# A change to a kernel

A Trainium2 kernel in Tile. Each change is traced through the code before it is run; then its result is given, and at the end why.

## The inputs

From the reference program:

~~~python
D_MODEL = 2048
BATCH = 1
SEQ = 512
DEPTH = 1
CHUNK = 64
PLE_DIM = 256
EPS = 1e-6
A_HEADS = 8
A_HEAD_DIM = 128
A_WIDTH = A_HEADS * A_HEAD_DIM
IDX_HEADS = 16
IDX_DIM = 64
TOPK_MAX = 256
R_HEADS = 8
R_KEY_DIM = 128
R_VAL_DIM = 128
R_WIDTH = R_HEADS * R_VAL_DIM
ROPE_BASE = 10000.0
N_BUCKETS = 32
MAX_DISTANCE = 128
SPLITS = (A_WIDTH, A_WIDTH, A_WIDTH, A_WIDTH,
          IDX_HEADS * IDX_DIM, IDX_DIM, IDX_HEADS,
          R_HEADS * R_KEY_DIM, R_HEADS * R_KEY_DIM,
          R_WIDTH, R_WIDTH,
          D_MODEL, D_MODEL)
IN_WIDTH = int(sum(SPLITS))
SPLIT_POINTS = tuple(int(s) for s in np.cumsum(SPLITS)[:-1])
kernel_name = 'hybrid_dsa_retention_gated_block'
_drawn_inputs = setup_inputs
def setup_inputs(seed: int = 0) -> dict:
    key = jax.random.key(seed)
    ks = jax.random.split(key, 14)
    f32 = jnp.float32
    x = jax.random.normal(ks[0], (BATCH, SEQ, D_MODEL), f32)
    p = jax.random.normal(ks[1], (DEPTH, BATCH, SEQ, PLE_DIM), f32)
    offsets = jax.random.randint(ks[2], (BATCH, 1), 0, 64) * CHUNK
    positions = (offsets + jnp.arange(SEQ)[None, :]).astype(jnp.int32)
    w_in = jax.random.normal(ks[3], (DEPTH, D_MODEL, IN_WIDTH), f32) * D_MODEL ** -0.5
    norm_gain = 1.0 + 0.02 * jax.random.normal(ks[4], (DEPTH, D_MODEL), f32)
    w_a_out = jax.random.normal(ks[5], (DEPTH, A_WIDTH, D_MODEL), f32) * A_WIDTH ** -0.5
    w_b_out = jax.random.normal(ks[6], (DEPTH, R_WIDTH, D_MODEL), f32) * R_WIDTH ** -0.5
    w_o = jax.random.normal(ks[7], (DEPTH, D_MODEL, D_MODEL), f32) * D_MODEL ** -0.5
    ret_gn_gain = 1.0 + 0.02 * jax.random.normal(ks[8], (DEPTH, R_WIDTH), f32)
    w_ple = jax.random.normal(ks[9], (DEPTH, PLE_DIM, D_MODEL), f32) * PLE_DIM ** -0.5
    w_ple_gate = jax.random.normal(ks[10], (DEPTH, D_MODEL, D_MODEL), f32) * D_MODEL ** -0.5
    rel_bias = 0.5 * jax.random.normal(ks[11], (N_BUCKETS, A_HEADS), f32)
    final_gain = 1.0 + 0.02 * jax.random.normal(ks[12], (D_MODEL,), f32)
    return {'x': x, 'p': p, 'positions': positions, 'w_in': w_in, 'norm_gain': norm_gain,
            'w_a_out': w_a_out, 'w_b_out': w_b_out, 'w_o': w_o, 'ret_gn_gain': ret_gn_gain,
            'w_ple': w_ple, 'w_ple_gate': w_ple_gate, 'rel_bias': rel_bias,
            'final_gain': final_gain}
def setup_inputs(seed=0):
    import zlib
    import numpy as np
    out = dict(_drawn_inputs(seed))
    spreads = {}
    factors = {'norm_gain': 4.383, 'ret_gn_gain': 8.0, 'rel_bias': 3.247, 'final_gain': 2.908}
    for name, (base, spread) in spreads.items():
        noise = np.random.default_rng([zlib.crc32(name.encode()), seed]).standard_normal(out[name].shape)
        drawn = base * np.exp(spread * noise) if base else spread * noise
        out[name] = __import__('jax').numpy.asarray(drawn.astype(out[name].dtype))
    for name, factor in factors.items():
        out[name] = (out[name] * factor).astype(out[name].dtype)
    return out
~~~

## The kernel

This version passes the check below. Parts that the changes do not touch are left out, as marked.

~~~python
import collections
import contextlib
import heapq
import math
import concourse.bass as bass
import concourse.tile as tile
from concourse import mybir
F32 = mybir.dt.float32
F32R = mybir.dt.float32r
BF = mybir.dt.bfloat16
I32 = mybir.dt.int32
AF = mybir.ActivationFunctionType
OP = mybir.AluOpType
L = 512
# ... lines 15 to 19 left out
NEG = -1e30
TOFF = [0, 128, 384, 768]
# ... lines 22 to 29 left out
def block_kernel(tc, xT, pT, posb, posq, w_in, w_v, w_ik, w_a, w_b, w_o, w_ple, w_gate,
                 w_gt, w_pt, fgb, tab, gains, cst, dec, out, out_a, out_b):
    nc = tc.nc
    pe, dve, act, pool, sp = nc.tensor, nc.vector, nc.scalar, nc.gpsimd, nc.sync
    with contextlib.ExitStack() as ctx:
        cp = ctx.enter_context(tc.tile_pool(name="consts", bufs=1))
        up = ctx.enter_context(tc.tile_pool(name="slots", bufs=U_BUFS))
        bp = ctx.enter_context(tc.tile_pool(name="big", bufs=BIG_BUFS))
        wp = ctx.enter_context(tc.tile_pool(name="weights", bufs=W_BUFS))
        sm = ctx.enter_context(tc.tile_pool(name="small", bufs=8))
        pp = ctx.enter_context(tc.tile_pool(name="psum", bufs=8, space=bass.MemoryType.PSUM))
        dp = ctx.enter_context(tc.tile_pool(name="dram", bufs=1, space=bass.MemoryType.DRAM))
        if MANUAL:
            ctx.enter_context(tc.manual_schedule())
        def U(name, dt=F32):
            return up.tile([128, L], dt, name=name, tag="u")
        def B(name, dt=F32):
            return bp.tile([128, 1280], dt, name=name, tag="b")
        def P(name):
            return pp.tile([128, L], F32, name=name, tag="p")
# ... lines 50 to 58 left out
        state = {"raw": 0, "split": 0, "rate": BG_RATE}
        in_raws = set()
        def raw(src, k0, nk, cols, plus=None):
            raws.append((src, k0, nk, cols, plus))
            return len(raws) - 1
        def block(src, chunks, cols=128):
            ids, k0 = [], 0
            for nk in chunks:
                ids.append(len(units))
                units.append((raw(src, k0, nk, cols), None, nk, cols))
                k0 += nk
            return ids
        def block_pair(s1, s2):
            b11, b12, b21, b22 = (s1, 0), (s2, 0), (s1, 8), (s2, 8)
            first = len(units)
            t = raw(*b12, 8, 128, b22)
            w11, w21, w22 = (raw(*b, 8, 128) for b in (b11, b21, b22))
            for r, plus in ((t, b11), (w11, b12), (w21, None), (w22, None), (t, w21), (t, None), (w11, None)):
                units.append((r, plus, 8, 128))
            return list(range(first, first + 7))
        def view(t, nk, cols):
            return t.rearrange("p a c -> p (a c)")[:, 0:nk * cols].rearrange("p (a c) -> p a c", c=cols)
        def add_block(r, b):
            src, k0 = b
            pool.dma_start(out=raw_tiles[r], in_=src[:, k0:k0 + 8, :], accum_op=OP.add)
        def load_to(n):
            need = max((u[0] for u in units[:n]), default=-1) + 1
            while state["raw"] < need:
                i = state["raw"]
                src, k0, nk, cols, plus = raws[i]
                if nk * cols <= L and i < 4:
                    t = U("wraw4").rearrange("p (a c) -> p a c", c=128)
                else:
                    t = wp.tile([128, 8, 128], F32, name="wraw", tag="wraw", bufs=RAW_BUFS)
                sp.dma_start(view(t, nk, cols), src[:, k0:k0 + nk, :])
                raw_tiles[i] = t
                if plus is not None:
                    add_block(i, plus)
                state["raw"] += 1
        def split_to(n):
            while state["split"] < min(n, len(units)):
                i = state["split"]
# ... lines 101 to 105 left out
                if i in in_raws:
                    t = wp.tile([128, 2, 512], F32R, name="whl", tag="wraw", bufs=RAW_BUFS)
                    h, l = t[:, 0:1], t[:, 1:2]
                elif nk * cols == L:
                    h, l = (U(n, F32R).rearrange("p (a c) -> p a c", c=cols) for n in ("wh4", "wl4"))
                else:
                    h, l = (view(wp.tile([128, 8, 128], F32R, name=n, tag=n), nk, cols) for n in ("wh", "wl"))
                act.activation(h, raw, AF.Copy)
                def rest(r=r, plus=plus, l=l, raw=raw, h=h):
                    if unfinished.pop(r, None) is None:
# ... lines 116 to 119 left out
                    elif plus is not None:
                        add_block(r, plus)
                unfinished[r] = rest
                later(1, rest)
                loaded[i] = (h, l)
                state["split"] += 1
        todo = collections.deque()
# ... lines 127 to 129 left out
        def later(n, f):
            if n <= 0:
                return f()
            tick[1] += 1
            heapq.heappush(soon, (tick[0] + n, tick[1], f))
        def step():
# ... lines 136 to 138 left out
            f = todo.popleft() if todo else None
            if f is not None:
# ... lines 141 to 143 left out
        def drain():
            while todo or soon:
                step()
        def ksteps(ids):
            return [(i, k) for i in ids for k in range(units[i][2])]
        def gemms(jobs, ahead=None, order=None, each=None):
            pss = [P(j[4]) for j in jobs]
            seqs = [ksteps(j[0]) for j in jobs]
            late = order is not None
            order = order or range(len(seqs[0]))
            for s in order:
                for ps, seq, (_, w, parts, c, _) in zip(pss, seqs, jobs):
                    i, k = seq[s]
                    if k == 0:
                        split_to(i + (ahead or AHEAD) - (late and s > 0))
# ... lines 159 to 162 left out
                    pe.matmul(o, h[:, k, w], a, start=(s == order[0]), stop=False)
                    pe.matmul(o, h[:, k, w], b, start=False, stop=False)
                    pe.matmul(o, l[:, k, w], a, start=False, stop=(s == order[-1]))
                    step()
                if each is not None:
                    each(s)
            return pss
        ALL = slice(0, L)
        def gemm(ids, parts, name, c=ALL, order=None):
# ... lines 172 to 182 stand in the diff
                f(t, x, y)
                done(t[:, LO], t[:, HI], i, c)
            def last():
                copy("e3", p)
                out(dve.tensor_sub, p, E["pv"], 1, HI)
                out(dve.tensor_add, r, E["e3"], 1, LO)
            after = {
                0: lambda: copy("pv", v),
                1: lambda: copy("e1", p),
                2: lambda: out(dve.tensor_sub, q, E["e1"], 0, LO),
                4: lambda: copy("e2", p),
                5: lambda: out(dve.tensor_sub, v, E["e2"], 0, HI),
                6: last,
            }
            banks = (v, p, q, r, p, v, p)
            runs = [(n, range(8), True) for n in range(7)]
            if late:
                runs[0:2] = [(n, range(7), False) for n in (0, 1)] + [(n, (7,), True) for n in (0, 1)]
            count = 0
            for n, ks, end in runs:
                i, o = ids[n], banks[n]
                if ks[0] == 0:
                    split_to(i + AHEAD - (late and n == 1))
                    load_to(i + AHEAD + LOADS)
                parts = (1, 0) if n in (4, 6) else (0, 1)
                for part in parts:
                    w, c = loaded[i][part], (ALL, LO)[part]
                    for k in ks:
                        pe.matmul(o[:, c], w[:, k], X[PRODUCTS[n]][k][:, c], start=(n < 4 and part == 0 and k == 0),
                                  stop=(part == parts[1] and k == 7), skip_group_check=True)
                        count += 1
                        if count % 2 == 0:
# ... lines 215 to 220 stand in the diff
            def parts(n, k, src, sign=1.0):
                t = U(name + n, F32R)
                act.activation(t[:, LO], src, AF.Copy, scale=sign)
                if sign > 0:
# ... lines 225 to 234 stand in the diff
                dve.tensor_sub(t2[:, LO], x[:, LO], x[:, HI])
                dve.tensor_sub(t1[:, LO], x[:, HI], y[:, HI])
                dve.tensor_sub(t1[:, HI], x[:, LO], t1[:, LO])
                dve.tensor_sub(t2[:, HI], y[:, LO], t1[:, HI])
            def one(k, i):
                if i == 0:
                    parts("a11", k, lo(k)[:, LO], -1.0)
                    parts("a12", k, hi(k)[:, LO])
                elif i == 1:
                    sums(k)
                    parts("s3", k, T[k][1][:, LO])
                elif i == 2:
                    parts("s1", k, T[k][0][:, LO])
                    parts("s2", k, T[k][0][:, HI])
                else:
                    parts("s4", k, T.pop(k)[1][:, HI])
                    parts("a22", k, hi(k)[:, HI])
            return X, one
        X_STEPS = 4
        K8 = (8, 8)
        col = lambda g, m: w_in[g + m]
        AQ, AK, AZ, IQ, RQ, RK, RZ, GA, GB = 0, 8, 16, 24, 32, 40, 48, 56, 72
        u_ik = block(w_ik, (2, 2, 4, 4, 4), 208)
        u_iq = [None] + [block(col(IQ, m), K8) for m in range(1, 8)]
        u_rv, u_av = ([block(w_v[i], (2,) * 8, 512) for i in g] for g in ((0, 1), (2, 3)))
        u_r, u_g = [], []
        for h in range(NH):
            u_r.append(block_pair(col(RQ, h), col(RK, h)))
            for n in (2 * h, 2 * h + 1):
                g, m = ((GB, 2 * n), (GA, 2 * n - 16))[n >= 8]
                u_g.append(block_pair(col(g, m), col(g, m + 1)))
        u_rz = [block_pair(col(RZ, m), col(RZ, m + 1)) for m in range(0, NH, 2)]
        u_qk = [block_pair(col(AQ, h), col(AK, h)) for h in range(NH)]
        u_az = [block_pair(col(AZ, h), col(AZ, h + 1)) for h in range(0, NH, 2)]
        u_wb = [block(w_b[m], (8,)) for m in range(16)]
        PAIRED = [m + 8 * i for m in range(8) for i in range(2)]
# ... lines 271 to 277 stand in the diff
        sp.dma_start(g_sb, gains)
        ng, fg, gn = g_sb[:, 0:16], g_sb[:, 16:32], g_sb[:, 32:40]
        xs = []
        for k in range(KT):
            if k in (1, 2, 4, 8, 12):
                load_to(state["raw"] + 1)
            if k < 10:
                t = U("xk")
                sp.dma_start(t, xT[:, k, :])
                xs.append(t)
            elif k % 2 == 0:
                t = B("xk2")
                sp.dma_start(t[:, 0:1024].rearrange("p (a c) -> p a c", a=2), xT[:, k:k + 2, :])
                xs += [t[:, 0:512], t[:, 512:1024]]
        cs = cp.tile([128, 130], F32, name="cs")
        ident, invf, halfpi = cs[:, 0:128], cs[:, 128:129], cs[:, 129:130]
# ... lines 294 to 312 stand in the diff
        wact = cp.tile([128, 16], F32, name="wact")
        act.activation(wact, mhalf, AF.Copy)
        ps_w = P("ps_warm")
        for i in range(WARM):
            pe.matmul(ps_w, warm[:, 0:128], warm, start=(i == 0), stop=(i == WARM - 1))
        def x_split(k):
            h = U("hh", F32R)
            l = U("hl", F32R)
            act.activation(h, xs[k], AF.Copy, scale=ng[:, k:k + 1])
            dve.scalar_tensor_tensor(l, xs[k], ng[:, k:k + 1], h.bitcast(F32), op0=OP.mult, op1=OP.subtract)
            hparts.append((h, l))
        def rstd_nat(name, ts=range(NT)):
            ps = P("ps_ms")
            for t in ts:
                pe.matmul(ps[:, t:t + 1], acc[0][:, tok(t)], ones[:, 0:1], start=True, stop=True)
            r = cp.tile([128, NT], F32, name=name)
# ... lines 329 to 332 left out
        def bcast(r, name, ts=range(NT)):
# ... lines 334 to 338 left out
            act.activation(o[:, c], ps[:, c], AF.Copy)
# ... lines 340 to 346 left out
        sp.dma_start(cs, cst)
        sp.dma_start(pos_i, posb)
        sp.dma_start(posq_i, posq)
        sp.dma_start(tb, tab)
        for k in range(2, KT):
            todo.append(lambda k=k: x_split(k))
            if k in (4, 5):
                todo.append(None)
            if k == 11:
                todo.extend([None] * 5)
        for k in range(KT):
            todo.extend([lambda k=k: rms_acc(xs[k], k), None])
        ps_ikw, ps_iq0 = gemms([(u_ik, slice(0, 80), hparts, ALL, "ps_ikw"),
                                (u_ik, slice(80, 208), hparts, slice(128, L), "ps_iq")], 2)
        def iq_split(ps):
            ta = U("ta", F32R)
            tz = U("tz", F32R)
            act.activation(ta[0:64, 128:], ps[0:64, 128:], AF.Copy)
            act.activation(tz[64:128, 128:], ps[64:128, 128:], AF.Copy)
# ... lines 366 to 368 left out
        R = {}
        kraw = U("kraw")
        act.activation(kraw[:80, :], ps_ikw[:80, :], AF.Copy)
        ix = iq_split(ps_iq0)
        def f_sum():
            dve.tensor_add(acc[0], acc[0], acc[1])
        def f_rnat():
            R["nat"] = rstd_nat("r_nat")
            acc[0] = acc[1] = None
            r2w = cp.tile([128, NT], F32, name="r2w")
            dve.tensor_mul(r2w, R["nat"], R["nat"])
            dve.tensor_scalar(r2w, r2w, 2.0 ** -5, None, op0=OP.mult)
            R["r2w"] = r2w
        wq = cp.tile([128, NT, 16], F32, name="wq")
        def f_keys1():
# ... lines 384 to 389 left out
            for t in range(NT):
                c = slice(128 * t, 128 * t + 64)
                dve.tensor_scalar(kn[:, c], ps[:, c], R["nat"][:, t:t + 1], None, op0=OP.mult)
                dve.tensor_scalar(wq[:, t, :], ps[:, 128 * t + 64:128 * t + 80], R["r2w"][:, t:t + 1], None,
# ... lines 394 to 399 left out
            R["k"] = kn, kmv, krs
        def f_keys2():
            kn, kmv, krs = R["k"]
# ... lines 403 to 408 left out
            R["kd"] = kd
        def f_keys3():
            ps = P("ps_kT")
            for t in range(NT):
                pe.transpose(ps[:, tok(t)], R["kd"][:, tok(t)], ident)
            ikh = U("ikh", F32R)
            ikl = U("ikl", F32R)
            act.activation(ikh, ps, AF.Copy)
            dve.tensor_sub(ikl, ps, ikh.bitcast(F32))
            R["ik"] = ikh, ikl
        relf = U("relf")
        thr = cp.tile([128, 128], F32, name="thr")
        d3 = cp.tile([128, 3, 32], BF, name="d3")
        def f_bcast():
            R["b"] = bcast(R["nat"], "r_b")[0]
        def f_pos():
            rel_i = U("rel_i", I32)
            pool.tensor_tensor(rel_i, pos_i, pos_i[:, 0:1].to_broadcast([128, L]), op=OP.subtract)
# ... lines 427 to 430 left out
            dl = cp.tile([128, 32], F32, name="dl")
# ... lines 432 to 436 left out
        def f_rope1():
# ... lines 438 to 443 left out
            R["ang"], R["kk"] = ang, kk
        def f_turns(i):
            ang = R["ang"]
            for c in (PI_A, PI_B, PI_C, PI_D)[2 * i:2 * i + 2]:
                dve.scalar_tensor_tensor(ang, R["kk"], -c, ang, op0=OP.mult, op1=OP.add)
            if i:
                dve.tensor_scalar(ang, ang, PI_CLAMP, -PI_CLAMP, op0=OP.min, op1=OP.max)
        def f_rope2():
            ang = R["ang"]
# ... lines 453 to 456 left out
            act.activation(ct, ang, AF.Sin, scale=-1.0, bias=halfpi)
            dve.tensor_scalar(st[0:64, :], st[0:64, :], -1.0, None, op0=OP.mult)
            R["ct"], R["st"] = ct, st
        N3 = [None] * 3
        todo.extend(N3 * 3 + [f_sum] + N3 * 3 + [f_rnat] + N3 * 3 + [f_bcast, None, f_keys1] + N3 * 3 + [f_keys2] + N3 * 2 + [f_keys3] + N3 * 2)
        later(80, f_pos)
        later(96, f_rope1)
        later(104, lambda: f_turns(0))
        later(112, lambda: f_turns(1))
        later(120, f_rope2)
        def index_score(n, lhsT, t):
            ikh, ikl = R["ik"]
# ... lines 469 to 473 left out
            rl = U("relu")
            act.activation(rl[:, :ln], ps[:, :ln], AF.Relu)
            if n == 0 and t == 1:
                R["isc"] = B("isc")
            a = R["isc"][:, IOFF[t]:IOFF[t] + ln]
            if n == 0:
                dve.tensor_scalar(a, rl[:, :ln], wq[:, t, n:n + 1], None, op0=OP.mult)
            else:
                dve.scalar_tensor_tensor(a, rl[:, :ln], wq[:, t, n:n + 1], a, op0=OP.mult, op1=OP.add)
        def index_tile(m, ix):
            todo.extend(N3)
            for s in range(2):
                for t in range(1, NT):
                    todo.append(lambda s=s, t=t: index_score(2 * m + s, ix[s], t))
        index_tile(0, ix)
# ... lines 489 to 496 stand in the diff
            dve.memset(mneg[:, 0:128], 0.0)
            dve.memset(mneg[0:64, 64:128], NEG)
        todo.append(f_masks)
        state["rate"] = BG_RATES[0]
        def topk_round(t, last):
            a = R["isc"][:, IOFF[t]:IOFF[t] + 128 * (t + 1)]
            m8 = S("m8", 8)
# ... lines 504 to 516 stand in the diff
            t, gs = b
            ln = 128 * (t + 1)
            if i == 0:
                bias_e[b] = bp.tile([128, 2560], BF, name="mk", tag="b")
            q = 4 * gs[i // 4] + i % 4
            dve.tensor_scalar(bias_e[b][:, ln * i:ln * i + ln], relf[:, :ln], thr[:, q:q + 1], None, op0=OP.is_ge)
        def bias_mm(b):
# ... lines 524 to 534 left out
        def bias_out(b, ps):
# ... lines 536 to 538 left out
            act.activation(e[:, :ln * len(gs)], ps[:, :ln * len(gs)], AF.Copy)
            for n, g in enumerate(gs):
                dst = bass.AP(tensor=scr.tensor, offset=scr.offset + 16 * (g % 8) * 1280 + TOFF[t],
                              ap=[[1280, 16], [128 * 1280, NH], [1, ln]])
                later(4 * n, lambda dst=dst, n=n: act.dma_start(dst, e[:, ln * n:ln * n + ln]))
# ... lines 544 to 546 left out
        hd = dp.tile([56, 128, L], F32, name="hd")
        x_at = {(n, k): hd[8 * i + k] for i, n in enumerate(PRODUCTS) for k in range(8)}
        xn = {}
        def xn_load(k):
            for i in (k, k + 8):
                xn[i] = U("xn")
                sp.dma_start(xn[i], xT[:, i, :])
        def xn_norm(k):
            for i in (k, k + 8):
                dve.scalar_tensor_tensor(xn[i], xn[i], ng[:, i:i + 1], R["b"], op0=OP.mult, op1=OP.mult)
        _, h_step = combos(lambda k: xn[k], lambda k: xn[k + 8], "h", lambda n, k: x_at[n, k])
        bg.append(lambda: xn_load(0))
        for k in range(8):
            if k < 7:
                bg.append(lambda k=k: xn_load(k + 1))
            bg.append(lambda k=k: xn_norm(k))
            bg.extend([lambda k=k, i=i: h_step(k, i) for i in range(X_STEPS)])
        for r in range(16):
            for t in range(1, NT):
                bg.append(lambda r=r, t=t: topk_round(t, r == 15))
        bg.append(mask_store)
        banks = [(t, tuple(range(8 * t + g, 8 * t + g + n))) for t, n in enumerate((4, 2, 1, 1)) for g in range(0, 8, n)]
        for n in range(0, len(banks), 2):
            two = banks[n:n + 2]
            bg.extend([lambda b=b, i=i: bias_mask(b, i) for b in two for i in range(4 * len(b[1]))])
            bg.append(lambda two=two: later(6, lambda: bias_banks(two)))
        def split(src, name, lag=0):
            h = U(name + "h", F32R)
            l = U(name + "l", F32R)
            later(lag, lambda: act.activation(h, src, AF.Copy))
            later(lag and lag + 1, lambda: dve.tensor_sub(l, src, h.bitcast(F32)))
            return h, l
# ... lines 579 to 582 left out
        def values(ids, name, each=lambda s: None):
            pss = [P("ps_vn") for _ in range(NT)]
            seq = ksteps(ids)
            for s, (i, k) in enumerate(seq):
# ... lines 587 to 596 left out
                each(s)
            return pss
        def normal(ps, name, t, dt=F32):
            v = U(name, dt)
            act.activation(v, ps, AF.Copy, scale=R["nat"][:, t:t + 1])
            return v
        yd, bd, zd, qd, kd = (dp.tile([NH, 128, L], F32, name=n) for n in ("yd", "bd", "zd", "qd", "kd"))
        vd = dp.tile([2, 7, 128, L], F32, name="vd")
        rd = dp.tile([2, NT, 128, L], F32, name="rd")
        def retention(h):
# ... lines 607 to 609 left out
            sp.dma_start(dect[:, 0:257], dec[:, h, :])
            sp.dma_start(rv.rearrange("p (t c) -> p t c", t=NT), rd[h // 4, :, :, hc].rearrange("t p c -> p t c"))
            ct, st = R["ct"], R["st"]
            E = {}
            def rotate(i, o):
                E[i] = o
                b = U("rb")
                act.activation(b[0:64, :], o[64:128, :], AF.Copy)
                act.activation(b[64:128, :], o[0:64, :], AF.Copy)
                later(3, lambda: dve.tensor_mul(o, o, ct))
                later(5, lambda: dve.tensor_mul(b, b, st))
                later(7, lambda: dve.tensor_add(o, o, b))
                if i:
                    for n, f in steps:
                        later(n, f)
# ... lines 625 to 637 left out
            def turn(src, n):
                ps = P("ps_t")
                for t in range(n):
                    pe.transpose(ps[:, tok(t)], src[:, tok(t)], ident)
                return ps[:, 0:128 * n]
            def keys(i):
                if i == 0:
                    E["pk"] = turn(E[1], 3)
                else:
                    E["kn"] = U("kn")
                    act.activation(E["kn"][:, 0:384], E["pk"], AF.Copy, scale=dect[:, 256:257])
            def states(i):
# ... lines 650 to 653 left out
                elif i == 1:
                    E["s"] = U("state")
                    act.activation(E["s"][:, 0:128], E["ps"][:, 0:128], AF.Copy)
# ... lines 657 to 679 left out
            def scale():
# ... lines 681 to 683 left out
                    dve.tensor_scalar(yn[:, tok(t)], E["py"][:, tok(t)], mv[:, 2 * t:2 * t + 1], rs[:, t:t + 1],
                                      op0=OP.subtract, op1=OP.mult)
# ... lines 686 to 725 left out
        def gate_pair(ids, finish):
            t = B("go")
            outs = [t[:, 0:512], t[:, 512:1024]]
            have = [0, 0]
            def done(c0, c1, i, q):
                o = outs[i]
                dve.tensor_add(o[:, q], c0, c1)
                have[i] += 1
                if have[i] == 2:
                    later(1, lambda: finish(i, o))
            gemm_pair(ids, Xh, done)
        def to(dst, func):
# ... lines 738 to 766 left out
        def attention_head(h):
# ... lines 768 to 771 left out
            def loads():
                for n, d in (("aq", qd), ("ak", kd)):
                    E[n] = U(n)
                    sp.dma_start(E[n], d[h])
                E["bm"] = B("bm")
                sp.dma_start(E["bm"], scr[h])
            def mask():
                pool.dma_start(out=E["bm"], in_=mnd, accum_op=OP.add)
            def values_load():
                if h % 4 == 0:
                    av[:] = [U("av", F32R) for _ in range(6)] + [U("av3")]
                    for i, t in enumerate(av):
                        sp.dma_start(t.bitcast(F32) if i < 6 else t, vd[h // 4, i])
                E["v"] = av[0:6:2], av[1:6:2], av[6]
            def parts(n):
                E[n + "s"] = split(E[n], n)
            def logits(t):
# ... lines 789 to 794 left out
                lg = E["bm"][:, TOFF[t]:TOFF[t] + ln]
                dve.tensor_tensor_reduce(out=lg, in0=ps[:, :ln], in1=lg, scale=1.0, scalar=-3e38,
                                         op0=OP.add, op1=OP.max, accum_out=mx[:, t:t + 1])
            def exps():
                nm = S("nm", 4)
                dve.tensor_scalar(nm, mx, -1.0, None, op0=OP.mult)
                for t in range(NT):
                    lg = E["bm"][:, TOFF[t]:TOFF[t] + 128 * (t + 1)]
                    act.activation(lg, lg, AF.Exp, bias=nm[:, t:t + 1], accum_out=sums[:, t:t + 1])
            def normalize():
                ri = S("ri", 4)
                dve.reciprocal(ri, sums)
                for t in range(NT):
                    lg = E["bm"][:, TOFF[t]:TOFF[t] + 128 * (t + 1)]
                    act.activation(lg, lg, AF.Copy, scale=ri[:, t:t + 1])
            def turn(i):
# ... lines 811 to 813 left out
                for n, (j, t) in enumerate(js):
                    pe.transpose(ps[:, tok(n)], E["bm"][:, TOFF[t] + 128 * j:TOFF[t] + 128 * j + 128], ident)
            def high(i):
                if i == 0:
                    E["p"] = B("pth", F32R), B("ptl", F32R)
                n = (512, 384, 256)[i]
                act.activation(E["p"][0][:, JOFF[i]:JOFF[i] + n], E["pt", i][:, 0:n], AF.Copy)
                if i == 1:
                    E["p3"] = U("p3")
                    act.activation(E["p3"][:, 0:128], E["pt", i][:, 384:512], AF.Copy)
# ... lines 824 to 829 left out
            def outs(n):
# ... lines 831 to 833 left out
                for i in range(3 * n, min(3 * n + 3, len(seq))):
# ... lines 835 to 837 left out
                    else:
                        pe.matmul(po[:, 128 * j:], E["v"][a][j][:, hc], E["p"][b][:, JOFF[j]:JOFF[j] + L - 128 * j],
                                  start=(i == 0), stop=(i == len(seq) - 1))
                if n == 3:
                    E["oT"] = U("oT")
                    act.activation(E["oT"], po, AF.Copy)
            def gate(i):
                if i == 0:
                    E["z"] = U("z")
                    sp.dma_start(E["z"], zd[h])
                elif i == 1:
                    dve.tensor_mul(E["z"], E["z"], E["oT"])
                else:
                    aparts.append(split(E["z"], "a"))
            steps = [(-18, loads), (-8, mask), (-5, lambda: parts("aq")), (-4, lambda: parts("ak")), (4, values_load)]
            steps += [(n, lambda t=t: logits(t)) for t, n in enumerate((6, 7, 8, 9))]
            steps += [(10, exps), (13, normalize), (15, lambda: gate(0))]
            steps += [(19, lambda i=i: turn(i)) for i in range(3)]
            steps += [(n, lambda i=i: high(i)) for i, n in enumerate((20, 20, 21))]
            steps += [(n, lambda i=i: low(i)) for i, n in enumerate((21, 21, 22))]
            steps += [(n, lambda i=i: outs(i)) for i, n in enumerate((25, 25, 27, 27))]
# ... lines 859 to 861 left out
        def b_load(h):
            t = U("bk")
            sp.dma_start(t, bd[h])
            later(25, lambda: bparts.append(split(t, "b", 1)))
        for n in range(NH // 2):
            if n == NH // 2 - 1:
                while bg:
                    bg.popleft()()
                for h in range(NH):
                    later(4 + 3 * h, lambda h=h: b_load(h))
                heads = [attention_head(h) for h in range(NH)]
                later(38, heads[0].pop(0)[1])
            gate_pair(u_az[n], to(zd[2 * n:2 * n + 2], AF.Silu))
        gates = collections.deque()
        def gate_load(m):
            if m < 16:
                gates.append(U("sg"))
                sp.dma_start(gates[-1], sgb[m])
        gate_load(0)
        gate_load(1)
        for h in range(NH):
            for n, f in heads[h]:
                later(max(n + HEAD * h + 10, 0), f)
        def project_b(m):
            gate_load(m + 2)
            pw = gemm(u_wb[m], bparts, "ps_w")
            s = gates.popleft()
            dve.tensor_mul(s, pw, s)
            later(4, lambda: sp.dma_start(mbs[m], s))
# ... lines 891 to 893 left out
        Xm, x_step = combos(lambda k: merged[k], lambda k: merged[k + 8], "m")
        for m in PAIRED:
            t = B("sm")
            s, o = t[:, 0:512], t[:, 512:1024]
            sp.dma_start(s, sga[m])
            sp.dma_start(o, mbs[m])
            merged[m] = o
            pw = gemm(u_wa[m], aparts, "ps_w")
            dve.tensor_mul(s, pw, s)
            dve.tensor_add(o, o, s)
            if m >= 8:
                todo.extend([lambda k=m - 8, i=i: x_step(k, i) for i in (1, 0, 2, 3)])
# ... lines 906 to 935 stand in the diff
            if m % 4 == 0:
                split_to(i + AHEAD)
                load_to(i + AHEAD + LOADS)
            h, l = loaded[i]
            ps = P("ps_pw")
            for k in range(2):
                a, b = pparts[k]
                w = 2 * (m % 4) + k
                pe.matmul(ps, h[:, w], a, start=(k == 0), stop=False)
                pe.matmul(ps, h[:, w], b, start=False, stop=False)
                pe.matmul(ps, l[:, w], a, start=False, stop=(k == 1))
                step()
# ... lines 948 to 981 stand in the diff
        def b_rms():
            ps = P("ps_mb")
            pe.matmul(ps[:, 0:1], acc[0][:, C3], ones[:, 0:1], start=True, stop=True)
            dve.tensor_scalar(r3[:, 2:3], ps[:, 0:1], 1.0 / D, EPS, op0=OP.mult, op1=OP.add)
        def turn_r():
            ps = P("ps_rn")
# ... lines 988 to 995 stand in the diff
                if k == 0:
                    split_to(i + AHEAD)
                    load_to(i + AHEAD + LOADS)
                h, l = loaded[i]
                c = C3 if natural else A
                a, b = parts[s][0][:, c], parts[s][1][:, c]
                first, last = s == 0, s == len(seq) - 1
                for ps, j in zip(pss, ms):
# ... lines 1004 to 1007 left out
                    else:
                        pe.matmul(ps[:, A], h[:, k, tok(j)], a, start=first, stop=False)
                        pe.matmul(ps[:, A], h[:, k, tok(j)], b, start=False, stop=False)
                        pe.matmul(ps[:, A], l[:, k, tok(j)], a, start=False, stop=last)
                    step()
        pgs = [P("ps_pg") for _ in range(4)]
        wide(u_t[0], rparts, pgs, range(4), False)
        sg = [U("sg") for _ in range(4)]
        for j in range(4):
            act.activation(sg[j][:, A], pgs[j][:, A], AF.Sigmoid)
        for j in range(4):
            pw = P("ps_pw")
            wide(u_t[1], pparts, [pw], [j], False)
            y = ys[MF + j]
            dve.tensor_mul(sg[j][:, A], pw[:, A], sg[j][:, A])
            (pool if j % 2 else dve).tensor_add(y[:, A], y[:, A], sg[j][:, A])
            act.activation(sg[j][:, A], y[:, A], AF.Square)
        for j in range(4):
            dve.tensor_add(acc[0][:, A], acc[0][:, A], sg[j][:, A])
            y = ys[MF + j]
            act.activation(y[:, A], y[:, A], AF.Copy, scale=fg[:, MF + j:MF + j + 1])
        F = {}
        def a_rms():
            F["ra"] = rstd_nat("ra", range(3))
        def a_bc():
            F["ba"] = bcast(F["ra"], "ba", range(3))
# ... lines 1034 to 1045 stand in the diff
        wide(u_t[0], rparts, [pg], [0], True)
        s = U("sg")
        act.activation(s, pg, AF.Sigmoid)
        wide(u_t[1], pparts, [pw], [0], True)
        drain()
        sq = U("sq")
        for i in range(2):
            c = slice(256 * i, 256 * i + 256)
            dve.tensor_mul(s[:, c], pw[:, c], s[:, c])
            dve.tensor_add(s[:, c], s[:, c], rn[:, c])
            act.activation(sq[:, c], s[:, c], AF.Square, accum_out=r3[:, i:i + 1])
# ... lines 1057 to 1059 left out
        rl = cp.tile([128, 1], F32, name="rl")
        pool.tensor_tensor(rl, e, mhalf[:, 0:1], op=OP.pow)
        dve.tensor_mul(s, s, fgn)
        bb = [P("ps_b3") for _ in range(2)]
        for b in bb:
            pe.matmul(b[:, 0:128], rl.to_broadcast([128, 128]), ident, start=True, stop=True)
        act.activation(s, s, AF.Copy, scale=rl)
        sp.dma_start(out_b, s)
        b3 = U("b3")
        act.activation(b3[:, 0:128], bb[0][:, 0:128], AF.Copy)
        for q in range(MF // 4):
            o = U("yo")
            for i in range(4):
                m = 4 * q + i
                if i == 3:
                    pool.tensor_mul(o[:, tok(i)], ys[m][:, C3], b3[:, 0:128])
                else:
# ... lines 1077 to 1086 stand in the diff
BG_RATE = 4
BG_RATES = (2, 20, 9)
HEAD = 13
WARM = 10
MANUAL = True
THR = [None, -90, -63, -45, -31, -22, -15, -11, -7, -6, -5, -4, -3, -2, -1, 0,
       1, 2, 3, 4, 5, 6, 7, 8, 12, 16, 23, 32, 46, 64, 91]
ROW = [15, 14, 13, 12, 11, 10, 9, 8, 7, 6, 5, 4, 3, 2, 1, 0,
       17, 18, 19, 20, 21, 22, 23, 24, 25, 26, 27, 28, 29, 30, 31]
def _layout(x, p, positions, w_in, norm_gain, w_a_out, w_b_out, w_o, ret_gn_gain,
# ... lines 1097 to 1099 left out
    def tiles(w, c=128):
# ... lines 1101 to 1106 left out
    o["xT"] = np.ascontiguousarray(np.asarray(x)[0].T.reshape(KT, 128, L).transpose(1, 0, 2))
    o["pT"] = np.ascontiguousarray(np.asarray(p)[0, 0].T.reshape(2, 128, L).transpose(1, 0, 2))
    pos = np.asarray(positions)[0]
    o["posb"] = np.ascontiguousarray(np.broadcast_to(pos[None, :], (128, L)))
# ... lines 1111 to 1121 left out
    o["w_gate"] = tiles(np.asarray(w_ple_gate)[0])
    o["w_gt"] = tiles(np.asarray(w_ple_gate)[0][:, 1536:], 512)
    o["w_pt"] = tiles(np.asarray(w_ple)[0][:, 1536:], 512)
    o["fgb"] = np.ascontiguousarray(np.broadcast_to(np.asarray(final_gain)[None, 1536:], (128, 512)))
# ... lines 1126 to 1151 left out
OUTS = {"y": (128, MF, L), "ya": (128, 16 - MF, 384), "yb": (128, 512)}
# ... lines 1153 to 1158 left out
def kernel(**inputs):
# ... lines 1160 to 1164 left out
    args = [nc.dram_tensor(n, a.shape, mybir.dt.from_np(a.dtype), kind="ExternalInput").ap()
            for n, a in arrays.items()]
    for n, shape in OUTS.items():
        args.append(nc.dram_tensor(n, shape, F32, kind="ExternalOutput").ap())
# ... lines 1169 to 1172 left out
~~~

## The check

Each version is built for the chip and then run in the instruction-level simulator with its race detector on. The run must end, and the outputs must be finite and agree with the reference within bounds. A version can fail by a data race, a semaphore race, a deadlock, NaN or inf, wrong values, a read of memory that it has not written, or a refusal by the build. The simulator fills memory that was never written with NaN and refuses most reads of bytes that still belong to an earlier tile. Tile gives a tile its slot at its first write; tiles of one tag take their slots in the order in which the code first writes them, while other ready work may be reordered; a deadlock over slots is found when the kernel is built. The race detector takes semaphore waits and drains, with what follows from them, as order. Queue order serves between TensorE's matmuls and transposes, except in the row-tile case below; on another engine it does not order a compute instruction's write after an earlier compute instruction's read, whatever the distance. It also counts as data races, when nothing orders them, two engines on one PSUM bank and 32-partition quadrant, reads included; two matmuls from different row tiles of one tiling mode into one bank and quadrant; and two Pool instructions in which different Q7 cores both read or both write the same 16 partitions, the cores being counted from each operand's start partition. A wait on an engine's compute instruction covers its earlier compute instructions. Most reads of SBUF or PSUM bytes last written under another tensor's name are refused, padding included.

## Change 1, to the kernel above

~~~diff
--- before.py
+++ after.py
@@ -172,11 +172,17 @@
             return gemms([(ids, slice(0, 128), parts, c, name)], order=order)[0]
         LO, HI = slice(0, 256), slice(256, 512)
         PRODUCTS = ("s3", "a11", "a12", "s4", "s2", "a22", "s1")
-        def gemm_pair(ids, X, done, late=False):
+        def gemm_pair(ids, X, done, late=False, each=None, e_raw=False):
             p, v, q, r = (P("ps_" + n) for n in ("p", "v", "q", "r"))
             E = {}
             def copy(n, src):
-                E[n] = U(n)
+                if not e_raw:
+                    E[n] = U(n)
+                else:
+                    j = ("pv", "e1", "e2", "e3").index(n)
+                    if j % 2 == 0:
+                        E["t", j // 2] = wp.tile([128, 2, 512], F32, name="e", tag="wraw", bufs=RAW_BUFS)
+                    E[n] = E["t", j // 2][:, j % 2, :]
                 act.activation(E[n], src, AF.Copy)
             def out(f, x, y, i, c):
                 t = U("e_t")
@@ -215,6 +221,8 @@
                             step()
                 if end and n in after:
                     after[n]()
+                if end and each is not None:
+                    each(n)
         def combos(lo, hi, name, keep=None):
             X = {n: [None] * 8 for n in PRODUCTS}
             T = {}
@@ -225,10 +233,11 @@
                     dve.tensor_sub(t[:, HI], src, t[:, LO].bitcast(F32))
                 else:
                     dve.scalar_tensor_tensor(t[:, HI], src, sign, t[:, LO].bitcast(F32), op0=OP.mult, op1=OP.subtract)
-                if keep is None:
+                to = keep and keep(n, k)
+                if to is None:
                     X[n][k] = t
                 else:
-                    later(6, lambda: sp.dma_start(keep(n, k), t.bitcast(F32)))
+                    later(6, lambda: sp.dma_start(to, t.bitcast(F32)))
             def sums(k):
                 x, y = lo(k), hi(k)
                 t1, t2 = T[k] = U("t1"), U("t2")
@@ -271,7 +280,7 @@
         u_wa = {m: block(w_a[m], (8,)) for m in PAIRED}
         u_d = [block_pair(w_o[m], w_o[m + 8]) for m in range(8)]
         u_p = [block(w_ple[:, 8 * q:8 * q + 8], (8,)) for q in range(MF // 4)]
-        u_e = [block(w_gate[m], K8) for m in range(MF)]
+        u_e = [block_pair(w_gate[m], w_gate[m + 1]) for m in range(0, MF, 2)]
         u_t = block(w_gt[0], (2,) * 3 + (1,) * 10, 512), block(w_pt[0], (1, 1), 512)
         in_raws.update(u_t[0][3:3 + IN_RAWS])
         g_sb = cp.tile([128, 40], F32, name="g_sb")
@@ -294,19 +303,23 @@
         pos_i = U("pos_i", I32)
         posq_i = cp.tile([128, 128], I32, name="posq_i")
         tb = cp.tile([128, 65], F32, name="tb")
-        ones = cp.tile([128, 128], F32, name="ones")
+        ones = cp.tile([128, 16], F32, name="ones")
         dve.memset(ones, 1.0)
         mhalf = cp.tile([128, 16], F32, name="mhalf")
         dve.memset(mhalf, -0.5)
         hparts = []
         acc = [None, None]
+        acc_b = [None]
         def rms_acc(src, k, c=ALL):
-            sq = U("sq")
-            act.activation(sq[:, c], src, AF.Square)
             i = k % 2
             if acc[i] is None:
-                acc[i] = sq
+                if i == 0 or acc_b[0] is None:
+                    acc_b[0] = B("acc")
+                acc[i] = acc_b[0][:, L * i:L * i + L]
+                act.activation(acc[i][:, c], src, AF.Square)
             else:
+                sq = U("sq")
+                act.activation(sq[:, c], src, AF.Square)
                 (pool, dve)[i].tensor_add(acc[i][:, c], acc[i][:, c], sq[:, c])
         warm = U("warm", BF)
         dve.memset(warm, 0.0)
@@ -489,8 +502,9 @@
         for m in range(1, 8):
             ix = iq_split(gemm(u_iq[m], hparts, "ps_iq", slice(128, L)))
             index_tile(m, ix)
-        mneg = cp.tile([128, 1280], BF, name="mneg")
         def f_masks():
+            R["mneg"] = bp.tile([128, 2560], BF, name="mneg", tag="b")
+            mneg = R["mneg"]
             for t in range(1, NT):
                 o = IOFF[t] + 128 * t + 64
                 dve.memset(R["isc"][0:64, o:o + 64], -3.2e38)
@@ -504,13 +518,13 @@
             dve.max(m8, a)
             dve.match_replace(out=a, in_to_replace=m8, in_values=a, imm_value=-3.39e38)
             if last:
-                dve.tensor_scalar(mneg[:, TOFF[t]:TOFF[t] + 128 * (t + 1)], a, -3.3e38, NEG,
+                dve.tensor_scalar(R["mneg"][:, TOFF[t]:TOFF[t] + 128 * (t + 1)], a, -3.3e38, NEG,
                                   op0=OP.is_gt, op1=OP.mult)
         scr = dp.tile([NH, 128, 1280], F32, name="scr")
         mnd = dp.tile([128, 1280], F32, name="mnd")
         def mask_store():
             t = B("mf")
-            dve.tensor_copy(t, mneg)
+            dve.tensor_copy(t, R["mneg"][:, 0:1280])
             later(20, lambda: sp.dma_start(mnd, t))
         bias_e = {}
         def bias_mask(b, i):
@@ -906,30 +920,50 @@
         rt = {}
         rparts = [None] * 16
         pparts = []
-        def r_split(m):
-            rparts[m] = split(rt[m], "r", 1)
+        rr = dp.tile([16, 128, L], F32, name="rr")
+        rq = dp.tile([7 * R_KEPT, 128, L], F32, name="rq")
+        r_at = {(n, k): rq[R_KEPT * i + k] for i, n in enumerate(PRODUCTS) for k in range(R_KEPT)}
+        Xr, r_step = combos(lambda k: rt[k], lambda k: rt[k + 8], "r", lambda n, k: r_at.get((n, k)))
+        def r_store(m):
+            for i in (m, m + 8):
+                sp.dma_start(rr[i], rt[i])
+        def r_parts(k, gap):
+            for i in (1, 0, 2, 3):
+                todo.append(lambda i=i: r_step(k, i))
+                todo.extend([None] * gap)
+        def r_load(n, k):
+            Xr[n][k] = U("r" + n, F32R)
+            sp.dma_start(Xr[n][k].bitcast(F32), r_at[n, k])
+        def r_loads(n):
+            for k in range(R_KEPT):
+                later((9, 24, 40)[max(n - 4, 0)] + k, lambda k=k: r_load(PRODUCTS[n], k))
+        def p_load(k):
+            t = U("pk")
+            sp.dma_start(t, pT[:, k, :])
+            later(18, lambda: pparts.append(split(t, "p", 1)))
         for m in range(8):
-            if m < 5:
-                x2 = B("x2")
-                xc = x2[:, 0:512], x2[:, 512:1024]
-            else:
-                xc = U("x1"), U("x2")
+            x2 = B("x2")
+            xc = x2[:, 0:512], x2[:, 512:1024]
             for i in range(2):
                 sp.dma_start(xc[i], xT[:, m + 8 * i, :])
                 rt[m + 8 * i] = xc[i]
             def done(c0, c1, i, q, xc=xc):
                 dve.tensor_add(xc[i][:, q], xc[i][:, q], c0)
                 dve.tensor_add(xc[i][:, q], xc[i][:, q], c1)
+            if m:
+                todo.extend([None] * 4)
+                if m <= R_KEPT:
+                    r_parts(m - 1, 6)
+                todo.append(lambda m=m: r_store(m - 1))
             if m == 7:
-                todo.extend([None] * 24)
                 for k in range(2):
-                    t = U("pk")
-                    sp.dma_start(t, pT[:, k, :])
-                    todo.append(lambda t=t: pparts.append(split(t, "p", 1)))
-                todo.extend([None] * 20)
-            gemm_pair(u_d[m], Xm, done, late=(m == 0))
-        R_ORDER = [k + 8 * i for i in range(2) for k in range(7)] + [7, 15]
-        todo.extend([lambda k=k: r_split(k) for k in R_ORDER])
+                    later(26 + k, lambda k=k: p_load(k))
+                later(30, lambda: r_parts(6, 2))
+            gemm_pair(u_d[m], Xm, done, late=(m == 0), each=r_loads if m == 7 else None)
+        todo.extend([None] * 3)
+        r_parts(7, 0)
+        todo.append(lambda: r_store(7))
+        r_parts(5, 0)
         pws = []
         for m in range(MF):
             i = u_p[m // 4][0]
@@ -948,34 +982,55 @@
             t = U("pw")
             act.activation(t, ps, AF.Copy)
             pws.append(t)
-        ys = []
+        ys = {}
         A, C3 = slice(0, 384), slice(384, 512)
-        rn, fgn = U("rn"), U("fgn")
-        sp.dma_start(fgn, fgb)
         ypair = {}
-        def residual(m):
-            if m < 6:
-                y = U("y")
+        def finish_y(m, s, r):
+            y = pws[m]
+            dve.tensor_mul(y, y, s)
+            pool.tensor_add(y, y, r)
+            later(4, lambda: rms_acc(y, m))
+            later(5, lambda: act.activation(y, y, AF.Copy, scale=fg[:, m:m + 1]))
+            ys[m] = y
+        def r_again(k, big):
+            t = B("rl") if big else None
+            src = (t[:, 0:L], t[:, L:2 * L]) if big else (U("rl"), U("rl"))
+            for i in range(2):
+                sp.dma_start(src[i], rr[k + i])
+            return src
+        def r_split(m, src):
+            rparts[m] = split(src, "r", 1)
+        def r_back(m):
+            if m < MF:
+                src = r_again(m, False)
             else:
-                if m % 2 == 0:
-                    ypair[m // 2] = B("y2")
-                y = ypair[m // 2][:, L * (m % 2):L * (m % 2) + L]
-            h, l = rparts[m]
-            pool.tensor_add(y, h.bitcast(F32), l.bitcast(F32))
-            ys.append(y)
-        def finish_y(m, s, pw, c):
-            y = ys[m]
-            dve.tensor_mul(s[:, c], pw[:, c], s[:, c])
-            dve.tensor_add(y[:, c], y[:, c], s[:, c])
-            rms_acc(y[:, c], m, c)
-            act.activation(y[:, c], y[:, c], AF.Copy, scale=fg[:, m:m + 1])
-        for m in range(MF):
-            pw = pws[m]
-            pg = gemm(u_e[m], rparts, "ps_pg", order=R_ORDER if m == 0 else None)
-            s = U("sg")
-            act.activation(s, pg, AF.Sigmoid)
-            residual(m)
-            finish_y(m, s, pw, ALL)
+                ypair[m // 2] = t = B("y2")
+                src = t[:, 0:L], t[:, L:2 * L]
+                for i in range(2):
+                    sp.dma_start(src[i], rr[m + i])
+                ys[m], ys[m + 1] = src
+            for i in range(2):
+                later(R_BACK + 4 * i, lambda i=i: r_split(m + i, src[i]))
+        for n in range(MF // 2):
+            t = B("go")
+            outs = t[:, 0:512], t[:, 512:1024]
+            rl = {}
+            have = [0, 0]
+            def done(c0, c1, i, q, n=n, outs=outs, rl=rl, have=have):
+                o = outs[i]
+                dve.tensor_add(o[:, q], c0, c1)
+                have[i] += 1
+                if have[i] == 2:
+                    later(1, lambda: act.activation(o, o, AF.Sigmoid))
+                    later(2, lambda: finish_y(2 * n + i, o, rl["r"][i]))
+            later(20, lambda n=n, rl=rl: rl.update(r=r_again(2 * n, True)))
+            if n == MF // 2 - 1:
+                for j in range(8):
+                    later(R_BACK_AT[j], lambda j=j: r_back(2 * j))
+            gemm_pair(u_e[n], Xr, done, e_raw=True)
+        pparts.clear()
+        for k in range(2):
+            later(12 + k, lambda k=k: p_load(k))
         r3 = cp.tile([128, 3], F32, name="r3")
         def b_sum():
             dve.tensor_add(acc[0], acc[0], acc[1])
@@ -988,8 +1043,9 @@
             for j in range(4):
                 pe.transpose(ps[:, tok(j)], ys[MF + j][:, C3], ident)
             act.activation(rn, ps, AF.Copy)
-        todo.extend([lambda j=j: residual(MF + j) for j in range(4)])
-        todo.extend([None] * 6 + [b_sum] + [None] * 5 + [b_rms, None, None, turn_r])
+        rn, fgn = U("rn"), U("fgn")
+        sp.dma_start(fgn, fgb)
+        todo.extend([None] * 24 + [b_sum] + [None] * 5 + [b_rms, None, None, turn_r])
         def wide(ids, parts, pss, ms, natural):
             seq = ksteps(ids)
             for s, (i, k) in enumerate(seq):
@@ -1034,12 +1090,11 @@
         def a_out(m):
             e, b = (pool, F["ba"][0]) if m in (0, 3, 6, 9, 12) else (dve, F["ba"][1])
             e.tensor_mul(ys[m][:, A], ys[m][:, A], b[:, A])
-            if m < 6:
+            if m < MF:
                 sp.dma_start(out[:, m, A], ys[m][:, A])
             elif m % 2:
                 t = ypair[m // 2][:, 0:2 * L].rearrange("p (a c) -> p a c", a=2)
-                o = out[:, m - 1:m + 1, A] if m < MF else out_a[:, m - MF - 1:m - MF + 1, :]
-                sp.dma_start(o, t[:, :, A])
+                sp.dma_start(out_a[:, m - MF - 1:m - MF + 1, :], t[:, :, A])
         todo.extend([None] * 5 + [a_rms] + [None] * 3 + [a_bc])
         todo.extend([lambda m=m: (a_out(m), a_out(m + 1)) for m in range(0, 16, 2)])
         pg, pw = P("ps_tg"), P("ps_tw")
@@ -1077,10 +1132,13 @@
                     dve.tensor_mul(o[:, tok(i)], ys[m][:, C3], bb[1][:, 0:128])
             sp.dma_start(out[:, 4 * q:4 * q + 4, C3], o.rearrange("p (a c) -> p a c", a=4))
 MF = 12
-U_BUFS = 68
+U_BUFS = 70
 BIG_BUFS = 5
 W_BUFS = 3
 RAW_BUFS = 7
+R_KEPT = 5
+R_BACK = 16
+R_BACK_AT = [9 + 7 * j for j in range(8)]
 IN_RAWS = 2
 AHEAD = 3
 LOADS = 5
~~~

### Trace

1. Hunks in order.
- `gemm_pair` gains `each` and `e_raw`. With `e_raw` its four copies sit in two `[128,2,512]` tiles of tag `wraw`.
- `parts` asks `keep(n, k)` per tile; `None` keeps the tile in SBUF.
- `u_e` becomes six `block_pair`s.
- `ones` shrinks to 16 columns. The accumulators become halves of a `B("acc")`. `mneg` moves from `cp` to tag `b`.
- The `u_d` loop stores sums to `rr` and combinations to `rq`, and reloads them by `r_load`. `pk` moves to `p_load`.
- The gate loop uses `gemm_pair(u_e[n], Xr, ...)`, `finish_y`, `r_again` and `r_back`. `ys` becomes a dict holding `pws` tiles.
- `rn` and `fgn` move later. `a_out` is reindexed. U_BUFS goes 68 to 70.

2. `e_raw` indexing. "pv" has j=0 and allocates `E["t",0]`; "e1" has j=1 and takes its half 1. "e2" has j=2 and allocates `E["t",1]`; "e3" has j=3. Copies come after products 0, 1, 4, 6, so each tile exists before its second half is used. `[:, j % 2, :]` is [128,512] in SBUF, legal for ACT to write and for DVE beside a PSUM input.

3. Can the `wraw` ring of 7 lock? A pair has raws t, w11, w21, w22. Splits run to i+3 and loads to i+8.
- n=0: four of this pair plus t' gives 5, then e0 makes 6.
- n=2: t, w11, w21 with t', w11', w21' is 6, plus e0 is 7. w21's last use follows unit 4's split, already emitted.
- n=3: t's last split (unit 5) is emitted before the w22' load, so w11 + 4 + e0 = 6, or 7 until the low part is done.
- n=4: 4 + 2 = 6.
- Last pair, n=4: u_t units 0..4 plus two e tiles is 7. n=5 splits u_t 0 before loading u_t 5, again 7; n=6 likewise.
No load waits for a split that sits behind it.

4. `keep`. For `"r"`, `r_at.get` gives a DRAM slice for k<5 and None for 5, 6, 7. `to = keep and keep(n, k)` tests a function's truth only, and `to` is local to each `parts` call, so the delayed store has its own target. `rq` has 35 rows and the highest index is 5*6+4 = 34.

5. Are the `rq` rows written before being read? `r_parts(m-1, 6)` for m=1..5 is 28 todo entries after 4 Nones. A pair has 112 matmuls and 56 steps, so each finishes within its pair. First reads are in m=7 at about step 8+9=17. k=4 was emitted in m=5. Closed.

6. Are k=5, 6, 7 in `Xr` before product 0 of the gate reaches them? k=6 is queued at step 30 of m=7 and takes 12 entries, done by about 42. k=7 and k=5 follow the pair: 3 + 4 + 1 + 4 = 12 entries, while the u_p loop takes 24 steps. Both are emitted. Product 6 ("s1", k<5) loads at 56+40+k, which is gate step 16 to 20; its first use is step 48. Products 5 and 4 load earlier still.

7. `rt` lifetimes. The x2 tiles of m=5, 6, 7 coexist in m=7: three of five `b` slots, and `acc` is not yet allocated. `r_store(m-1)` is queued after that pair's last `done`, so `rr` gets finished sums.

8. U slots. During u_p: 51 X tiles, 4 of `pparts`, up to 12 `pws`: 67, plus short temporaries. In the gate: 56 + 12 = 68 once "s1" arrives, `pparts` having had their last read. Two slots remain for `e_t` and `sq`; is that a cycle? `e_t` is freed by the adds in `done` directly behind it on DVE, and `sq` by one add whose other inputs are already there. Neither needs a later U tile. It is tight but moves.

9. Last pair. Product n frees 8 tiles at step 8(n+1). `r_back` runs at 9, 16, 23, ..., 58, taking two `u` tiles while m < MF and, 16 and 20 steps on, two pairs of parts. At step 9: 60 + 2. At step 30: 24 freed, 8 loads and the first parts added, well under 70. At the end: 32 parts + 12 ys.

10. Are `rparts` emitted before `wide` reads them? `wide` over four banks takes 4 steps per s from step 56, so s=2j starts at 56+8j. Parts are written by about 9+7j+22 = 31+7j. For j=7 that is 80 against 112. `pparts` is cleared after the pair, then refilled by step 56+32=88; its next reader comes after 64 steps of `wide`, at 120.

11. `finish_y` binding. `done` binds n, outs, rl, have as defaults; i and o are per call. `rl["r"]` is set at step 20 and output 0 is complete after product 5, step 48. The later `rl = cp.tile(...)` does not touch the default. `pool.tensor_add(y, y, r)` has SBUF operands only. Square at +4 precedes the in-place scaling at +5, so the sum sees unscaled y.

12. `acc`. In the first pass k=0 allocates and k=1 takes the other half. After `f_rnat` both are None; m=0 finishes before m=1, so i==0 allocates anew. `b_sum` comes 25 entries after step 56, at 81; the last `rms_acc` is near 62. `turn_r` near 90 reads ys[12..15], assigned at 51 and 58, and only columns A change later.

13. `b` slots at the end: acc, go, rl, two y2 = 5; the previous pair's go and rl have their last readers at step 2. In the first phase there are three xk2 plus acc, then isc.

14. `mneg`: memset of 0:128, then the last topk writes 128:384, 384:768, 768:1280; `mask_store` reads 0:1280, all written under that name. It holds one `b` slot through topk beside isc and go. Part of retention is in left-out lines.

15. `ones`: the printed readers take `ones[:, 0:1]`; the left-out lines of `bcast` cannot be checked. Space: +4096 for U, -2560 for mneg, -448 for ones, net +1088 bytes. The small pool is partly left out, so no total can be formed.

16. Algebra: `w_gate[m]`, `w_gate[m+1]` use the same `block_pair` and `combos` scheme as `w_o`, with lo=rt[k], hi=rt[k+8]; outputs 0 and 1 are m and m+1. `out_a` for m=13 gives 0:2 and for m=15 gives 2:4. Correct.

17. Weighing: no certain fault was found. The riskiest new access is PE's reading of `Xr` tiles reloaded from `rq` with 68 of 70 U slots taken. It is closed by `later((9, 24, 40)[max(n - 4, 0)] + k, ...)`, which emits each load after its store and before its product. The remaining risks are a slot deadlock or the space total. The forecast is that the version passes.

Verdict before the run: it passes the check (chance of passing: 77 in 100).

### Result

The version deadlocked.

~~~text
DeadlockException: Deadlock detected!
Tile sg_16954 (needed by I-16958, InstActivation from kernel.py::1073) is waiting for a slot of tag 'u' of pool 'slots' (bufs=70); all of that tag's slots are held by fgn_16630, ph_16797, ph_16802, pl_16798, pl_16803, pw_15233, pw_15251, pw_15272, pw_15289, pw_15318, pw_15339, pw_15348, pw_15359, pw_15377, pw_15390, pw_15399, pw_15408, rh_16477, rh_16490, rh_16504, rh_16522, rh_16536, rh_16556, rh_16570, rh_16592, rh_16607, rh_16644, rh_16664, rh_16684, rh_16702, rh_16722, rh_16740, rh_16756, rl_16478, rl_16491, rl_16505, rl_16523, rl_16537, rl_16557, rl_16571, rl_16593, rl_16608, rl_16645, rl [cut]
Tile ps_tg_17010 (needed by I-17012, InstMatmult from kernel.py::1061) is waiting for a slot of tag 'p' of pool 'psum' (bufs=8); all of that tag's slots are held by ps_pg_16632, ps_pg_16633, ps_pg_16634, ps_pg_16635, ps_pw_16962, ps_pw_16972, ps_pw_16982, ps_pw_16992.
If the tiles on a line above must be live at the same time, raise bufs= for their tag or give some of them another tag.
  line 1227, in kernel: with tile.TileContext(nc) as tc:
~~~

## Trying a fix

sg_16954, the first of the four tiles of `sg = [U("sg") for _ in range(4)]`, finds all 70 slots of tag `u` held. The list is cut; recounted: 32 `rparts`, 4 `pparts`, 12 `pws`, fgn, rn and 20 `wh4`/`wl4` of `u_t` (ten units of `nk * cols == L` outside `in_raws`) make 70. The natural `wide` reads parts and weights again, so none is free. It starts with ps_tg_17010, which waits for a bank; four are held by ps_pg, freed by those `sg` writes, and four by ps_pw: a cycle. `ys[m] = y` set it off, keeping all twelve `pws` in `u` past `a_out`; before, six `y` stood there. A repair has to supply slots outside `u`. Tag `b` holds only `acc` and two `y2` then, so two of its five slots carry the four `sg` halves without more space.

~~~diff
--- before.py
+++ after.py
@@ -1069,5 +1069,6 @@
         pgs = [P("ps_pg") for _ in range(4)]
         wide(u_t[0], rparts, pgs, range(4), False)
-        sg = [U("sg") for _ in range(4)]
+        sgt = [B("sg") for _ in range(2)]
+        sg = [t[:, L * i:L * i + L] for t in sgt for i in range(2)]
         for j in range(4):
             act.activation(sg[j][:, A], pgs[j][:, A], AF.Sigmoid)
~~~

The sigmoids then need two `b` slots, released by the last pair's `go` and `rl`, and the banks of ps_pg come free for ps_tg. From there each natural step of `wide` releases two `rparts`, so later `u` tiles fit beside the 70. Tag `b` peaks at five of five: `acc`, two `y2`, two `sg`. Pool sizes stay. What remains is a fault behind the deadlock, such as a race or wrong values in the new stores and reloads. Chance of passing: 76 in 100.

The patched version passed the check.

The run confirms that moving the four `sg` halves to tag `b` removes the cycle at the 70 slots of `u`; it was not run on a chip. The patch cures the fault and keeps the whole change. It gives up two spare `b` slots, so the sigmoids wait until the last pair's `go` and `rl` are released. That each natural step releases two `rparts` rests on the left-out branch of `wide`. The sentence that a repair has to supply slots outside `u` was too strict: the message also names a higher `bufs`, which would need SBUF space that the printed lines do not settle, and that was not run.

## Why change 1 failed

A tile keeps its slot until its last use, and Tile hands out the slots of a tag in the order of the first writes in the code. A cycle closes when the next slot depends on a pass that itself waits for the writer of that slot. Before the change 65 `u` slots of 68 were taken here, the `sq` accumulator included. Three `sg` tiles fitted at once; their sigmoids gave back banks, and the natural `wide`, once started, likely released the parts that the fourth needed.

On a chip. The build stops while the instructions are being ordered, so no program exists and nothing reaches a chip.

The trace in hindsight. Step 9 ended its count too early. Its "32 parts + 12 ys" leaves out the four `pparts`, the 20 weight halves, `rn` and `fgn`, which stand beside them by the end of the first `wide` calls. The forecast in step 17, that the version passes, was false. Step 3 followed `u_t` only through tag `wraw`, and step 10 followed `wide` only for the order of `rparts` and `pparts`. No step placed the halves of `u_t` in a pool.

The version before the change was already tight. Change 1 turned 6 long-lived outputs into 12, took one accumulator out of the tag and added 2 slots, so three spare slots became none. Step 8 watched the gate phase, and step 17 took its 68 of 70 slots for the tight place. The fault lay one phase later, although step 17 did list a slot deadlock as a remaining risk.

To carry over. When a change lengthens the life of tiles in a shared tag, recount that tag in every later phase. Include weight tiles that the split code places there by shape and that a second pass reads again, and check whether the next tile's slot depends on that pass.
